# A change to a kernel

A Trainium2 kernel in raw Bass. Each change is traced through the code before it is run; then its result is given, and at the end why.

## The inputs

From the reference program:

~~~python
D_MODEL = 1024
BATCH = 1
SEQ = 256
DEPTH = 2
N_MIXERS = 3
D_FF = 2816
RMS_EPS = 1e-6
S5_WIDTH = D_MODEL
S5_GROUP = 16
S5_GROUPS = S5_WIDTH // S5_GROUP
S5_STATE = 64
S5_CHUNK = 128
S5_DT_MIN = 1e-3
S5_DT_MAX = 1e-1
SB_HEAD_DIM = 64
SB_HEADS = D_MODEL // SB_HEAD_DIM
SB_BLOCK = 128
LRU_WIDTH = D_MODEL
LRU_BLOCK_WIDTH = 256
LRU_BLOCKS = LRU_WIDTH // LRU_BLOCK_WIDTH
LRU_CONV = 4
LRU_C = 8.0
N_S5 = len(range(0, DEPTH, N_MIXERS))
N_SB = len(range(1, DEPTH, N_MIXERS))
N_LRU = len(range(2, DEPTH, N_MIXERS))
kernel_name = "hybrid_s5_stickbreak_rglru_macaron"
~~~

The reference program's inputs, by name, type and shape:

~~~text
x: float32 [1, 256, 1024]
ffn1_norm: float32 [2, 1024]
ffn1_w_in: float32 [2, 1024, 5632]
ffn1_w_out: float32 [2, 2816, 1024]
mix_norm: float32 [2, 1024]
ffn2_norm: float32 [2, 1024]
ffn2_w_in: float32 [2, 1024, 5632]
ffn2_w_out: float32 [2, 2816, 1024]
final_norm: float32 [1024]
s5_w_in: float32 [1, 1024, 1024]
s5_lam_re: float32 [1, 64, 64]
s5_lam_im: float32 [1, 64, 64]
s5_log_dt: float32 [1, 64]
s5_b_re: float32 [1, 64, 64, 16]
s5_b_im: float32 [1, 64, 64, 16]
s5_c_re: float32 [1, 64, 16, 64]
s5_c_im: float32 [1, 64, 16, 64]
s5_d: float32 [1, 1024]
s5_w_out: float32 [1, 1024, 2048]
sb_w_qkv: float32 [1, 1024, 3072]
sb_w_out: float32 [1, 1024, 1024]
lru_w_in: float32 [0, 1024, 2048]
lru_conv_w: float32 [0, 4, 1024]
lru_conv_b: float32 [0, 1024]
lru_w_a: float32 [0, 4, 256, 256]
lru_b_a: float32 [0, 4, 256]
lru_w_x: float32 [0, 4, 256, 256]
lru_b_x: float32 [0, 4, 256]
lru_lambda: float32 [0, 1024]
lru_w_out: float32 [0, 1024, 1024]
~~~

## The kernel

This version passes the check below. Parts that the changes do not touch are left out, as marked.

~~~python
import math
from contextlib import ExitStack
import concourse.bass as bass
from concourse import mybir
F32, F32R, BF16, I32 = mybir.dt.float32, mybir.dt.float32r, mybir.dt.bfloat16, mybir.dt.int32
ALU = mybir.AluOpType
ACT = mybir.ActivationFunctionType
P = 128
SEQ = 256
D = 1024
DF = 2816
KB = D // P
NF = DF // P
EPS = 1e-6
RAW = 3
RING = 4
FFN_UNITS = 3 * NF
S5_IN, S5_OUT = KB, 2 * KB
FFN_BASE = [0, FFN_UNITS + S5_IN + S5_OUT]
S5_BASE = FFN_UNITS
FFN_BASE += [FFN_BASE[1] + FFN_UNITS]
ATT_BASE = FFN_BASE[2] + FFN_UNITS
FFN_BASE += [ATT_BASE + 4 * KB]
UNITS = FFN_BASE[3] + FFN_UNITS
BODY = 4
TURNS = (NF - 2) // BODY
assert (NF - 2) % BODY == 0 and (3 * BODY) % RAW == 0 and (3 * BODY) % RING == 0
GROUP, STATE = 16, 64
PAIRS = 32
CH = 2 * GROUP
STEPS = 4
CHUNKS = SEQ // STEPS
QUARTERS = 4
QP = PAIRS // QUARTERS
HEAD = 64
NEG = -1e30
TWO_PI = 2 * math.pi
C1 = 6.28125
C2 = 2029 / 1048576
C3 = TWO_PI - C1 - C2
def gate_unit(base, f):
    return base + 3 * f - 1
def trunk(nc, x_in, gains, wstream, lam_re, lam_im, log_dt, b_re, b_im, c_re, c_im, skip, out):
    with ExitStack() as ctx:
        def sb(name, shape, dt=F32):
            return ctx.enter_context(nc.sbuf_tensor(name, shape, dt))
        def sem(name):
            return ctx.enter_context(nc.semaphore(name))
# ... lines 49 to 62 left out
        ident = sb("ident", [P, P])
        par = sb("par", [P, 20, PAIRS])
        par_i = sb("par_i", [P, PAIRS], I32)
        skip_col = sb("skip_col", [P, PAIRS])
        arena = sb("arena", [P, 26 * 1024])
        with nc.sbuf_tensor("low_part", [P, 4096], F32) as low:
# ... lines 69 to 72 left out
        toep = arena[:, 4096:8192].rearrange("p (a s) -> p a s", a=PAIRS)
        state_out = arena[:, 8192:16384].rearrange("p (r a s) -> p r a s", r=2, a=PAIRS)
        b_pow = arena[:, 16384:24576].rearrange("p (r a s) -> p r a s", r=2, a=PAIRS)
        c_zero = arena[:, 24576:26624].rearrange("p (r a s) -> p r a s", r=2, a=PAIRS)
        b_raw = arena[:, 0:1024].rearrange("p (r a h) -> p r a h", r=2, a=PAIRS)
        c_raw = arena[:, 1024:2048].rearrange("p (r a h) -> p r a h", r=2, a=PAIRS)
        prep_tmp = arena[:, 2048:4096].rearrange("p (r a s) -> p r a s", r=2, a=PAIRS)
        rot = arena[:, 16384:20480].rearrange("p (r a c) -> p r a c", r=2, a=PAIRS)
        rho = arena[:, 20480:22528].rearrange("p (a c) -> p a c", a=PAIRS)
        u = arena[:, 22528:24576].rearrange("p (a c) -> p a c", a=PAIRS)
        rot_tmp = arena[:, 24576:26624].rearrange("p (r a c) -> p r a c", r=2, a=PAIRS)
        skip_tmp = arena[:, 16384:20480].rearrange("p (a s) -> p a s", a=PAIRS)
        state = arena[:, 24576:25600].rearrange("p (k a c) -> p k a c", k=2, a=QP)
        pool_tmp = arena[:, 25600:26624].rearrange("p (k a c) -> p k a c", k=2, a=QP)
        mod = tmp[:, :, :, :].rearrange("p a b t -> p (a b t)").rearrange("p (k n) -> p k n", k=4)
# ... lines 88 to 102 left out
        acc = ctx.enter_context(nc.psum_tensor("acc", [P, 4, 512], F32))
        gu = ctx.enter_context(nc.psum_tensor("gu", [P, 2, 512], F32))
        mx = ctx.enter_context(nc.psum_tensor("mx", [P, 2, 512], F32))
# ... lines 106 to 108 left out
        gain_loaded, s5_loaded = sem("gain_loaded"), sem("s5_loaded")
# ... lines 110 to 114 left out
        gu_scaled, silu_ready, h_ready = sem("gu_scaled"), sem("silu_ready"), sem("h_ready")
        hhi_ready, hlo_ready = sem("hhi_ready"), sem("hlo_ready")
        const_ready, eps_ready = sem("const_ready"), sem("eps_ready")
        par_dve, par_act = sem("par_dve"), sem("par_act")
        matrices_ready, turned, kernels_done = sem("matrices_ready"), sem("turned"), sem("kernels_done")
        prep_dve, prep_act = sem("prep_dve"), sem("prep_act")
        rot_ready = sem("rot_ready")
# ... lines 122 to 134 left out
        def z_of(q):
            return u[:, QP * q:QP * (q + 1), :].rearrange("p a c -> p (a c)").rearrange(
                "p (j i h) -> p j i h", j=STEPS, i=4)
        def turned_z(q):
            return (gu, mx)[q // 2][:, q % 2, :].rearrange("p (j t c) -> p t c j", j=STEPS, t=2)
        def diagonal(t):
            return bass.AP(t.tensor, t.offset, [list(t.ap[0]), [256, 2], [1, P]])
        block = ctx.enter_context(nc.Block())
        def slot(ring, unit):
            return unit % ring
        @block.sync
        def _(sp):
            def load(unit, s, turn):
                if turn is not None:
                    sp.wait_ge(lo_ready, turn)
                sp.dma_start(raw[:, s, :], wstream[unit] if isinstance(unit, int)
                             else wstream[bass.ds(unit, 1)].rearrange("a p n -> (a p) n")).then_inc(raw_in[s], 16)
            for s in range(RAW):
                load(s, s, None)
                if s < 2:
                    sp.dma_start(x[:, 4 * s:4 * s + 4, :], x_in[:, 4 * s:4 * s + 4, :]).then_inc(x_loaded[s], 16)
            turns = UNITS // RAW
            with sp.Fori(1, turns) as i:
                for s in range(RAW):
                    load(RAW * i + s, s, RAW * i + (s - RAW + 1))
            for unit in range(RAW * turns, UNITS):
                load(unit, slot(RAW, unit), unit - RAW + 1)
            for d in range(KB):
                sp.wait_ge(y_ready, d + 1)
                sp.dma_start(out[:, d, :], g_out[:, d, :]).then_inc(stored, 16)
            sp.wait_ge(stored, 16 * KB)
        @block.scalar
        def _(act):
            def split_hi(unit, s_raw, s_ring, known=None):
                act.wait_ge(raw_in[s_raw], 16 * (known if known is not None else unit // RAW + 1))
                if not isinstance(unit, int) or unit >= RING:
                    act.wait_ge(unit_done, unit - RING + 1)
                act.activation(w_hi[:, s_ring, :], raw[:, s_raw, :], ACT.Copy).then_inc(hi_ready, 1)
            def split_after(done):
                if done + RING < UNITS:
                    n = done + RING
                    split_hi(n, n % RAW, n % RING)
            def silu(n, f):
                act.wait_ge(gu_scaled, NF * n + f + 1)
                act.activation(tmp[:, f % 2, 2, :], tmp[:, f % 2, 0, :], ACT.Silu).then_inc(silu_ready, 1)
            def round_h(n, f):
                act.wait_ge(h_ready, NF * n + f + 1)
                act.activation(h_hi[:, f % 2, :], tmp[:, f % 2, 3, :], ACT.Copy).then_inc(hhi_ready, 1)
# ... lines 183 to 190 left out
            def ffn_first(n, norm_index):
                root(norm_index)
                split_after(FFN_BASE[n])
                silu(n, 0)
                split_after(FFN_BASE[n] + 1)
                round_h(n, 0)
            def ffn_second(n):
                g = gate_unit(FFN_BASE[n], 1)
                split_after(g)
                silu(n, 1)
                split_after(g + 1)
                round_h(n, 1)
                split_after(g + 2)
            def ffn_turn(n, i):
                base = FFN_BASE[n]
                for m in range(BODY):
                    g0 = gate_unit(base, 2 + m)
                    f0 = NF * n + 2 + m
                    for k in range(3):
# ... lines 210 to 222 left out
                        act.activation(w_hi[:, n0 % RING, :], raw[:, n0 % RAW, :],
                                       ACT.Copy).then_inc(hi_ready, 1)
            def ffn_loop(n, first, last):
                with act.Fori(first, last) as i:
                    ffn_turn(n, i)
            def norm_block(n, d):
                if n == 0:
                    act.wait_ge(x_loaded[d // 4], 16)
                    act.wait_ge(gain_loaded, 16)
                else:
                    act.wait_ge(x_ready, KB * (n - 1) + d + 1)
                act.activation(g_hi[:, d, :], x[:, d, :], ACT.Copy,
                               scale=gain[:, n, d:d + 1]).then_inc(ghi_ready, 1)
                if d == 0:
                    if n:
                        act.wait_ge(sum_ready, n)
                    act.activation(ssq[:, :], x[:, d, :], ACT.Square).then_inc(sq_ready, 1)
                else:
                    if d >= 3:
                        act.wait_ge(sq_added, (KB - 1) * n + d - 2)
                    act.activation(tmp[:, d % 2, 0, :], x[:, d, :], ACT.Square).then_inc(sq_ready, 1)
            def norm(n):
                for d in range(KB):
                    norm_block(n, d)
            def s5_parameters():
                pr = lambda k: par[:, k, :]
                act.wait_ge(s5_loaded, 16 * 9)
                act.activation(pr(3), pr(2), ACT.Exp).then_inc(par_act, 1)
                act.wait_ge(par_dve, 1)
                act.activation(pr(6), pr(4), ACT.Exp).then_inc(par_act, 1)
                act.wait_ge(par_dve, 2)
                act.activation(pr(9), pr(7), ACT.Sin).then_inc(par_act, 1)
                act.activation(pr(10), pr(8), ACT.Sin).then_inc(par_act, 1)
            def s5_prepare():
                for k in range(1, 16, 2):
                    act.wait_ge(turned, k + 1)
                    act.activation(state_in[k // 8][:, 4 * (k % 8):4 * (k % 8) + 4, :],
                                   mx[:, 1, :].rearrange("p (a s) -> p a s", a=4), ACT.Copy).then_inc(prep_act, 1)
            def s5_mixer():
                b = S5_BASE
# ... lines 263 to 265 left out
                def gelu(q):
                    act.wait_ge(y_done, q + 1)
                    act.activation(z_of(q), acc[:, q, :].rearrange("p (i j h) -> p j i h", i=4, j=STEPS),
                                   ACT.Gelu_apprx_tanh).then_inc(z_ready, 1)
                def round_z(q):
                    act.wait_ge(z_turned, q + 1)
                    act.activation(m_hi[:, 2 * q:2 * q + 2, :].rearrange("p t (c j) -> p t c j", j=STEPS),
                                   turned_z(q), ACT.Copy).then_inc(m_hi_ready, 2)
# ... lines 274 to 340 left out
            def last_squares():
                for d in range(KB):
                    act.wait_ge(x_ready, 5 * KB + d + 1)
                    act.activation(squares_out[:, d, :], x[:, d, :], ACT.Square).then_inc(sq_ready, 1)
# ... lines 345 to 351 left out
            for unit in (2, 3):
                split_hi(unit, unit % RAW, unit % RING)
            ffn_first(0, 0)
            s5_parameters()
            ffn_second(0)
            ffn_loop(0, 0, PREP_TURN)
            s5_prepare()
            ffn_loop(0, PREP_TURN, TURNS)
            norm(1)
# ... lines 361 to 376 left out
        def _(dve):
            count = [0]
            def step(ins):
                count[0] += 1
                ins.then_inc(dve_step, 1)
                dve.wait_ge(dve_step, count[0])
            def split_lo(n):
                dve.wait_ge(hi_ready, n + 1)
                dve.tensor_tensor(w_lo[:, n % RING, :], raw[:, n % RAW, :], w_hi[:, n % RING, :].bitcast(F32),
                                  ALU.subtract).then_inc(lo_ready, 1)
            def split_after(done):
                if done + RING < UNITS:
                    split_lo(done + RING)
            def scale_gu(m, wait_units):
                dve.wait_ge(unit_done, wait_units)
                dve.tensor_tensor(tmp[:, m, 0:2, :], gu[:, m, :].rearrange("p (r t) -> p r t", r=2),
                                  rstd[:, :].unsqueeze(1).broadcast_to([P, 2, SEQ]), ALU.mult).then_inc(gu_scaled, 1)
# ... lines 394 to 401 left out
            def ffn_first(n, norm_index):
                root(norm_index)
                scale_gu(0, FFN_BASE[n] + 2)
                split_after(FFN_BASE[n])
                hidden(0, NF * n + 1)
                split_after(FFN_BASE[n] + 1)
            def ffn_second(n):
                g = gate_unit(FFN_BASE[n], 1)
                split_after(g)
                scale_gu(1, g + 2)
                split_after(g + 1)
                hidden(1, NF * n + 2)
                split_after(g + 2)
# ... lines 415 to 431 left out
            def ffn_loop(n, first, last):
                with dve.Fori(first, last) as i:
                    ffn_turn(n, i)
            def root(n):
                dve.wait_ge(root_ready, n + 1)
                dve.reciprocal(rstd[:, :], rstd[:, :]).then_inc(rstd_ready, 1)
                dve.wait_ge(rstd_ready, n + 1)
            def low_part(n, d):
                dve.wait_ge(ghi_ready, KB * n + d + 1)
                dve.scalar_tensor_tensor(g_lo[:, d, :], x[:, d, :], gain[:, n, d:d + 1], g_hi[:, d, :].bitcast(F32),
                                         ALU.mult, ALU.subtract).then_inc(g_ready, 1)
            def ffn_update(n, bank):
                if bank < 3:
                    dve.wait_ge(acc_ready, 3 * n + bank + 1)
                else:
                    dve.wait_ge(unit_done, FFN_BASE[n] + FFN_UNITS)
                two = x[:, 2 * bank:2 * bank + 2, :].rearrange("p k t -> p (k t)")
                dve.scalar_tensor_tensor(two, acc[:, bank, :], 0.5, two, ALU.mult, ALU.add).then_inc(x_ready, 2)
            def norm(n, layer):
                for bank in range(5):
                    if bank < 4:
                        ffn_update(layer, bank)
                    if bank:
                        dve.wait_ge(x_ready, KB * (n - 1) + 2 * bank)
                        low_part(n, 2 * bank - 2)
                        low_part(n, 2 * bank - 1)
            def s5_parameters():
                pr = lambda k: par[:, k, :]
                tt_ = lambda a, b_, c, op: dve.tensor_tensor(pr(a), pr(b_), pr(c), op)
                tt = lambda *o: step(tt_(*o))
                dve.wait_ge(par_act, 1)
                tt(4, 0, 3, ALU.mult)
                tt_(5, 1, 3, ALU.mult).then_inc(par_dve, 1)
                dve.wait_ge(par_dve, 1)
                step(dve.tensor_scalar(par_i[:, :], pr(5), 1 / TWO_PI, None, ALU.mult))
                step(dve.tensor_copy(pr(11), par_i[:, :]))
                step(dve.scalar_tensor_tensor(pr(7), pr(11), -C1, pr(5), ALU.mult, ALU.add))
                step(dve.scalar_tensor_tensor(pr(7), pr(11), -C2, pr(7), ALU.mult, ALU.add))
                step(dve.scalar_tensor_tensor(pr(7), pr(11), -C3, pr(7), ALU.mult, ALU.add))
                step(dve.tensor_scalar(pr(7), pr(7), 0.5, None, ALU.mult))
                step(dve.scalar_tensor_tensor(pr(8), pr(7), -1.0, pr(7), ALU.mult, ALU.max))
                dve.tensor_scalar(pr(8), pr(8), -1.0, math.pi / 2, ALU.mult, ALU.add).then_inc(par_dve, 1)
                dve.wait_ge(par_dve, 2)
                dve.wait_ge(par_act, 4)
                step(dve.scalar_tensor_tensor(pr(13), pr(9), 2.0, pr(10), ALU.mult, ALU.mult))
                tt(11, 9, 9, ALU.mult)
                step(dve.tensor_scalar(pr(12), pr(11), -2.0, 1.0, ALU.mult, ALU.add))
                tt(14, 6, 12, ALU.mult)
                tt(15, 6, 13, ALU.mult)
                tt(3, 0, 0, ALU.mult)
                tt(4, 1, 1, ALU.mult)
                tt(3, 3, 4, ALU.add)
                step(dve.reciprocal(pr(3), pr(3)))
                step(dve.tensor_scalar(pr(5), pr(14), -1.0, None, ALU.add))
                tt(7, 5, 0, ALU.mult)
                tt(8, 15, 1, ALU.mult)
                tt(9, 15, 0, ALU.mult)
                tt(10, 5, 1, ALU.mult)
                tt(7, 7, 8, ALU.add)
                tt(9, 9, 10, ALU.subtract)
                tt(16, 7, 3, ALU.mult)
                tt(17, 9, 3, ALU.mult)
                for _ in range(2):
                    tt(7, 12, 12, ALU.mult)
                    tt(8, 13, 13, ALU.mult)
                    step(dve.scalar_tensor_tensor(pr(9), pr(12), 2.0, pr(13), ALU.mult, ALU.mult))
                    tt(12, 7, 8, ALU.subtract)
                    step(dve.tensor_copy(pr(13), pr(9)))
                tt(18, 6, 6, ALU.mult)
                tt_(19, 18, 18, ALU.mult).then_inc(par_dve, 1)
            def s5_prepare():
                for k in range(0, 16, 2):
                    dve.wait_ge(turned, k + 1)
                    dve.tensor_copy(state_in[k // 8][:, 4 * (k % 8):4 * (k % 8) + 4, :],
                                    mx[:, 0, :].rearrange("p (a s) -> p a s", a=4)).then_inc(prep_dve, 1)
                for k in range(8):
                    dve.wait_ge(kernels_done, k + 1)
                    src = mx[0:CH, k % 2, :].rearrange("p (a s) -> p a s", a=4)
                    for j in range(STEPS):
                        last = dve.tensor_copy(toep[CH * j:CH * (j + 1), 4 * k:4 * k + 4, CH * j:P],
                                               src[:, :, 0:P - CH * j])
                    last.then_inc(prep_dve, 1)
            def s5_scale_u(q):
                dve.wait_ge(unit_done, S5_BASE + 2 * q + 2)
                if q == 0:
                    dve.wait_ge(rot_ready, 1)
                for j in range(STEPS):
                    for i in range(4):
                        src = acc[CH * i:CH * (i + 1), q, :].rearrange("p (t c j) -> p t c j", t=2, j=STEPS)[:, :, :, j]
                        r = rstd[CH * i:CH * (i + 1), :].rearrange("p (c j) -> p c j", j=STEPS)[:, :, j]
                        dst = u[CH * j:CH * (j + 1), QP * q:QP * (q + 1), :].rearrange(
                            "p (t i) c -> p t i c", t=2)[:, :, i, :]
                        last = dve.tensor_tensor(dst, src, r.unsqueeze(1).broadcast_to([CH, 2, CHUNKS]), ALU.mult)
                last.then_inc(u_ready, 1)
# ... lines 526 to 599 left out
            def attention():
# ... lines 601 to 646 left out
                for cb in range(KB):
                    dve.wait_ge(unit_done, b + 3 * KB + cb + 1)
                    dve.tensor_tensor(x[:, cb, :], x[:, cb, :], gu[:, cb % 2, 0:SEQ], ALU.add).then_inc(x_ready, 1)
                    if cb:
                        low_part(5, cb - 1)
# ... lines 652 to 660 left out
            split_lo(2)
            split_lo(3)
            ffn_first(0, 0)
            s5_parameters()
            ffn_second(0)
            ffn_loop(0, 0, PREP_TURN)
            s5_prepare()
# ... lines 668 to 690 left out
        def _(pe):
# ... lines 692 to 724 left out
            def ffn_first(n, norm_index):
                if n:
                    pe.wait_ge(gu_scaled, NF * n - 1)
                if n == 1:
                    pe.wait_ge(mix_read, KB - 1)
                if n == 3:
                    pe.wait_ge(x_ready, 5 * KB - 1)
                two_units(gu[:, 0, :], FFN_BASE[n], g_ready, KB * norm_index, g_hi, g_lo)
                squares(norm_index)
            def ffn_second(n):
                g = gate_unit(FFN_BASE[n], 1)
                if n:
                    pe.wait_ge(gu_scaled, NF * n)
                if n == 1:
                    pe.wait_ge(mix_read, KB)
                if n == 3:
                    pe.wait_ge(x_ready, 5 * KB)
                pe.wait_ge(lo_ready, g + 1)
                column_unit(gu[:, 1, 0:SEQ], g % RING)
                pe.wait_ge(lo_ready, g + 2)
                column_unit(gu[:, 1, SEQ:2 * SEQ], (g + 1) % RING)
                pe.wait_ge(lo_ready, g + 3)
                pe.wait_ge(hlo_ready, NF * n + 1)
                down_unit((g + 2) % RING, 0, first=True)
            def ffn_loop(n, first, last):
                base = FFN_BASE[n]
                with pe.Fori(first, last) as i:
                    for m in range(BODY):
                        g0 = gate_unit(base, 2 + m)
                        f0 = NF * n + 2 + m
                        pe.wait_ge(gu_scaled, BODY * i + (f0 - 1))
                        pe.wait_ge(lo_ready, 3 * BODY * i + (g0 + 1))
                        column_unit(gu[:, m % 2, 0:SEQ], g0 % RING)
                        pe.wait_ge(lo_ready, 3 * BODY * i + (g0 + 2))
                        column_unit(gu[:, m % 2, SEQ:2 * SEQ], (g0 + 1) % RING)
                        pe.wait_ge(lo_ready, 3 * BODY * i + (g0 + 3))
                        pe.wait_ge(hlo_ready, BODY * i + f0)
                        down_unit((g0 + 2) % RING, (m + 1) % 2)
# ... lines 763 to 767 left out
            def s5_prepare():
                pe.wait_ge(matrices_ready, 1)
                pe.wait_ge(const_ready, 1)
                for k in range(16):
                    if k >= 2:
                        pe.wait_ge((prep_dve, prep_act)[k % 2], k // 2)
                    for a in range(4):
                        mm = pe.transpose(mx[:, k % 2, P * a:P * (a + 1)], b_pow[:, k // 8, 4 * (k % 8) + a, :],
                                          ident[:, :])
                    mm.then_inc(turned, 1)
                for k in range(8):
                    if k == 0:
                        pe.wait_ge(prep_dve, 8)
                    elif k == 1:
                        pe.wait_ge(prep_act, 8)
                    else:
                        pe.wait_ge(prep_dve, 8 + k - 1)
                    for a in range(4):
                        pair = 4 * k + a
                        for r in range(2):
                            pe.matmul(mx[0:CH, k % 2, P * a:P * a + CH], b_pow[:, r, pair, 3 * CH:4 * CH],
                                      c_zero[:, r, pair, :], start=r == 0, stop=r == 1)
                        for r in range(2):
                            mm = pe.matmul(mx[0:CH, k % 2, P * a + CH:P * (a + 1)], b_pow[:, r, pair, 3 * CH:4 * CH],
                                           state_out[:, r, pair, 0:3 * CH], start=r == 0, stop=r == 1)
                    mm.then_inc(kernels_done, 1)
            def s5_inflow(q):
                pe.wait_ge(u_ready, q + 1)
                if q >= 2:
                    pe.wait_ge(inflow_read, q - 1)
                bank = (gu, mx)[q % 2]
                for a in range(QP):
                    for r in range(2):
                        mm = pe.matmul(bank[:, r, CHUNKS * a:CHUNKS * (a + 1)], state_in[r][:, QP * q + a, :],
                                       u[:, QP * q + a, :], start=True, stop=True)
                mm.then_inc(inflow_done, 1)
                for a in range(QP):
                    pe.matmul(y_of(q, a), u[:, QP * q + a, :], toep[:, QP * q + a, :],
                              start=a % 4 == 0, stop=False, skip_group_check=True)
            def y_of(q, a):
                rows = slice(CHUNKS * (a // 4), CHUNKS * (a // 4 + 1))
                return acc[rows, q, P * (a % 4):P * (a % 4 + 1)]
# ... lines 810 to 825 left out
                def project(k):
                    pe.wait_ge(lo_ready, b + k + 1)
                    column_unit(acc[:, k // 2, SEQ * (k % 2):SEQ * (k % 2 + 1)], (b + k) % RING)
# ... lines 829 to 969 left out
        def _(pool):
            count = [0]
            def step(ins):
                count[0] += 1
                ins.then_inc(pool_step, 1)
                pool.wait_ge(pool_step, count[0])
            def norm(n):
                for d in range(1, KB):
                    pool.wait_ge(sq_ready, KB * n + d + 1)
                    if d > 1:
                        pool.wait_ge(sq_added, (KB - 1) * n + d - 1)
                    pool.tensor_tensor(ssq[:, :], ssq[:, :], tmp[:, d % 2, 0, :], ALU.add).then_inc(sq_added, 1)
                pool.wait_ge(sq_added, (KB - 1) * (n + 1))
                pool.sem_inc(ssq_ready, 1)
            def halves(fn):
                for g2 in range(2):
                    fn(slice(STATE * g2, STATE * (g2 + 1)), slice(GROUP * g2, GROUP * (g2 + 1)))
            def times(dst_re, dst_im, re, im, l_re, l_im, t, conj):
                tt = pool.tensor_tensor
                step(tt(t[0], re, l_re, ALU.mult))
                step(tt(t[1], im, l_im, ALU.mult))
                step(tt(dst_re, t[0], t[1], ALU.add if conj else ALU.subtract))
                step(tt(t[0], im, l_re, ALU.mult))
                step(tt(t[1], re, l_im, ALU.mult))
                step(tt(dst_im, t[0], t[1], ALU.subtract if conj else ALU.add))
            def s5_matrices():
                pool.wait_ge(s5_loaded, 16 * 9)
                pool.wait_ge(par_dve, 3)
                wide = lambda k, n: par[:, k, :].unsqueeze(2).broadcast_to([P, PAIRS, n])
                t = [prep_tmp[:, r, :, 0:GROUP] for r in range(2)]
                base_b = [b_pow[:, r, :, 3 * CH:4 * CH] for r in range(2)]
                for r in range(2):
                    step(pool.tensor_tensor(t[0], b_raw[:, r], wide(16, GROUP), ALU.mult))
                    step(pool.tensor_tensor(t[1], b_raw[:, 1 - r], wide(17, GROUP), ALU.mult))
                    halves(lambda rows, cols: step(pool.tensor_tensor(
                        base_b[r][rows, :, cols], t[0][rows], t[1][rows], (ALU.subtract, ALU.add)[r])))
                    halves(lambda rows, cols: step(pool.tensor_scalar(
                        c_zero[rows, r, :, cols], c_raw[rows, r], (1.0, -1.0)[r], None, ALU.mult)))
                t = [prep_tmp[:, r] for r in range(2)]
                l_re, l_im = wide(14, CH), wide(15, CH)
                for j in (2, 1, 0):
                    blk = [[b_pow[:, r, :, CH * k:CH * (k + 1)] for r in range(2)] for k in (j, j + 1)]
                    times(*blk[0], *blk[1], l_re, l_im, t, False)
                for j in range(STEPS):
                    dst = [state_out[:, r, :, CH * j:CH * (j + 1)] for r in range(2)]
                    src = [state_out[:, r, :, CH * (j - 1):CH * j] if j else c_zero[:, r] for r in range(2)]
                    times(*dst, *src, l_re, l_im, t, True)
            def s5_tables():
                pool.wait_ge(prep_dve, 16)
                pool.wait_ge(prep_act, 8)
                wide = lambda k, n: par[:, k, :].unsqueeze(2).broadcast_to([P, PAIRS, n])
                step(pool.tensor_tensor(skip_tmp, ident[:, :].unsqueeze(1).broadcast_to([P, PAIRS, P]),
                                        skip_col[:, :].unsqueeze(2).broadcast_to([P, PAIRS, P]), ALU.mult))
                step(pool.tensor_tensor(toep, toep, skip_tmp, ALU.add))
                step(pool.memset(rot[:, 0, :, 0:1], 1.0))
                step(pool.memset(rot[:, 1, :, 0:1], 0.0))
                step(pool.tensor_scalar(rho, par[:, 19, :].unsqueeze(2).broadcast_to([P, PAIRS, CHUNKS]), 1.0, None,
                                        ALU.mult))
                step(pool.memset(rho[:, :, 0:1], 0.0))
                n = 1
                while n < CHUNKS:
                    t = [rot_tmp[:, r, :, 0:n] for r in range(2)]
                    times(rot[:, 0, :, n:2 * n], rot[:, 1, :, n:2 * n], rot[:, 0, :, 0:n], rot[:, 1, :, 0:n],
                          wide(12, n), wide(13, n), t, False)
                    n *= 2
                    if n < CHUNKS:
                        t = [rot_tmp[:, r, :, 0] for r in range(2)]
                        s_ = rot_tmp[:, 0, :, 1]
                        step(pool.tensor_tensor(t[0], par[:, 12, :], par[:, 12, :], ALU.mult))
                        step(pool.tensor_tensor(t[1], par[:, 13, :], par[:, 13, :], ALU.mult))
                        step(pool.tensor_tensor(s_, par[:, 12, :], par[:, 13, :], ALU.mult))
                        step(pool.tensor_tensor(par[:, 12, :], t[0], t[1], ALU.subtract))
                        step(pool.tensor_scalar(par[:, 13, :], s_, 2.0, None, ALU.mult))
            def s5_imaginary(q):
# ... lines 1044 to 1050 left out
                pool.tensor_tensor(state[:, 1, :, 1:CHUNKS], pool_tmp[:, 0, :, 0:CHUNKS - 1],
                                   pool_tmp[:, 1, :, 0:CHUNKS - 1], ALU.add).then_inc(imag_ready, 1)
                pool.wait_ge(imag_ready, q + 1)
            def attention_masks():
                pool.wait_ge(x_ready, 2 * KB)
                step(pool.memset(nones, -1.0))
                step(pool.memset(keep, 1.0))
                step(pool.memset(big, 0.0))
                step(pool.affine_select(out=ntri, in_=nones, compare_op=ALU.is_ge, fill=0.0, base=0,
                                        pattern=[[-1, P]], channel_multiplier=1))
                step(pool.affine_select(out=keep, in_=keep, compare_op=ALU.is_gt, fill=0.0, base=0,
                                        pattern=[[1, P]], channel_multiplier=-1))
                step(pool.affine_select(out=big, in_=big, compare_op=ALU.is_gt, fill=NEG, base=0,
                                        pattern=[[1, P]], channel_multiplier=-1))
                step(pool.tensor_copy(ident_b, ident[:, :]))
                pool.tensor_copy(big_b, big).then_inc(att_const, 1)
            step(pool.memset(ident[:, :], 0.0))
            step(pool.affine_select(out=ident[:, :], in_=ident[:, :], compare_op=ALU.not_equal, fill=1.0, base=0,
                                    pattern=[[-1, P]], channel_multiplier=1))
            pool.memset(ones[:, :], 1.0).then_inc(const_ready, 1)
            norm(0)
            for dst, src in ((par[:, 0, :], lam_re), (par[:, 1, :], lam_im),
                             (par[0:STATE, 2, :], log_dt[0:1, :].broadcast_to([STATE, PAIRS])),
                             (par[STATE:P, 2, :], log_dt[1:2, :].broadcast_to([STATE, PAIRS])),
                             (b_raw[:, 0], b_re), (b_raw[:, 1], b_im), (c_raw[:, 0], c_re), (c_raw[:, 1], c_im),
                             (skip_col[:, :], skip)):
                pool.dma_start(dst, src).then_inc(s5_loaded, 16)
            step(pool.memset(b_pow[:, :, :, 3 * CH:4 * CH], 0.0))
            step(pool.memset(c_zero, 0.0))
            step(pool.memset(toep, 0.0))
            s5_matrices()
            pool.sem_inc(matrices_ready, 1)
            s5_tables()
# ... lines 1084 to 1089 left out
            attention_masks()
            for n in (3, 4, 5):
                norm(n)
PREP_TURN = 4
def lay_out(a):
    import numpy as np
    stream = np.empty((UNITS, P, D), np.float32)
    at = [0]
    def put(block):
        stream[at[0]] = block
        at[0] += 1
    def columns(w, c):
        put(w[:, P * c:P * (c + 1)].reshape(KB, P, P).transpose(1, 0, 2).reshape(P, D))
    def ffn(w_in, w_out):
        for f in range(NF):
            columns(w_in, f)
            columns(w_in, NF + f)
            if f:
                put(w_out[P * (f - 1):P * f])
        put(w_out[P * (NF - 1):])
    ffn(a["ffn1_w_in"][0], a["ffn1_w_out"][0])
    for c in range(KB):
        columns(a["s5_w_in"][0], c)
    for c in range(KB):
        columns(a["s5_w_out"][0], c)
        columns(a["s5_w_out"][0], KB + c)
    ffn(a["ffn2_w_in"][0], a["ffn2_w_out"][0])
    ffn(a["ffn1_w_in"][1], a["ffn1_w_out"][1])
    qkv = a["sb_w_qkv"][0]
    for k in range(KB):
        put(qkv[P * k:P * (k + 1), 2 * D:])
    for c in range(KB):
        columns(qkv, c)
        columns(qkv, KB + c)
    for c in range(KB):
        columns(a["sb_w_out"][0], c)
    ffn(a["ffn2_w_in"][1], a["ffn2_w_out"][1])
    def block_vector(g):
        return g.reshape(KB, P).T
    def states(m):
        m = m.reshape(PAIRS, 2, STATE, *m.shape[2:])
        return m.transpose(1, 2, 0, *range(3, m.ndim)).reshape(P, PAIRS, *m.shape[3:])
    gains = np.stack([block_vector(g) for g in (
        a["ffn1_norm"][0], a["mix_norm"][0], a["ffn2_norm"][0], a["ffn1_norm"][1], a["mix_norm"][1],
        a["ffn2_norm"][1], a["final_norm"])], axis=1)
    return {
        "x_in": a["x"][0].T.reshape(KB, P, SEQ).transpose(1, 0, 2),
        "gains": gains,
        "wstream": stream,
        "lam_re": states(a["s5_lam_re"][0]),
        "lam_im": states(a["s5_lam_im"][0]),
        "log_dt": a["s5_log_dt"][0].reshape(PAIRS, 2).T,
        "b_re": states(a["s5_b_re"][0]),
        "b_im": states(a["s5_b_im"][0]),
        "c_re": states(a["s5_c_re"][0].transpose(0, 2, 1)),
        "c_im": states(a["s5_c_im"][0].transpose(0, 2, 1)),
        "skip": np.concatenate([a["s5_d"][0].reshape(PAIRS, CH).T] * STEPS),
    }
def kernel(**inputs):
# ... lines 1149 to 1153 left out
    for name, a in lay_out({k: np.asarray(v) for k, v in inputs.items()}).items():
        a = np.ascontiguousarray(a)
        arrays[f"{name}_dram"] = a
        args.append(nc.dram_tensor(f"{name}_dram", a.shape, mybir.dt.from_np(a.dtype), kind="ExternalInput").ap())
    out = nc.dram_tensor("out_dram", (P, KB, SEQ), F32, kind="ExternalOutput").ap()
# ... lines 1159 to 1162 left out
~~~

## The check

Each version is built for the chip and then run in the instruction-level simulator with its race detector on. The run must end, and the outputs must be finite and agree with the reference within bounds. A version can fail by a data race, a semaphore race, a deadlock, NaN or inf, wrong values, a read of memory that it has not written, or a refusal by the build. The simulator fills memory that was never written with NaN and refuses most reads of bytes that still belong to an earlier tile.

## Change 1, to the kernel above

~~~diff
--- before.py
+++ after.py
@@ -76,12 +76,14 @@
         c_zero = arena[:, 24576:26624].rearrange("p (r a s) -> p r a s", r=2, a=PAIRS)
         b_raw = arena[:, 0:1024].rearrange("p (r a h) -> p r a h", r=2, a=PAIRS)
         c_raw = arena[:, 1024:2048].rearrange("p (r a h) -> p r a h", r=2, a=PAIRS)
-        prep_tmp = arena[:, 2048:4096].rearrange("p (r a s) -> p r a s", r=2, a=PAIRS)
+        prep_tmp = [low[:, 2048 * k:2048 * k + 2048].rearrange("p (a j h) -> p a j h", a=PAIRS, j=STEPS)
+                    for k in range(2)]
+        powers = arena[:, 2048:2560].rearrange("p (w r a k) -> p w r a k", w=2, r=2, a=PAIRS)
+        skip_diag = arena[0:CH, 2560:3584].rearrange("p (a c) -> p a c", a=PAIRS)
         rot = arena[:, 16384:20480].rearrange("p (r a c) -> p r a c", r=2, a=PAIRS)
         rho = arena[:, 20480:22528].rearrange("p (a c) -> p a c", a=PAIRS)
         u = arena[:, 22528:24576].rearrange("p (a c) -> p a c", a=PAIRS)
         rot_tmp = arena[:, 24576:26624].rearrange("p (r a c) -> p r a c", r=2, a=PAIRS)
-        skip_tmp = arena[:, 16384:20480].rearrange("p (a s) -> p a s", a=PAIRS)
         state = arena[:, 24576:25600].rearrange("p (k a c) -> p k a c", k=2, a=QP)
         pool_tmp = arena[:, 25600:26624].rearrange("p (k a c) -> p k a c", k=2, a=QP)
         mod = tmp[:, :, :, :].rearrange("p a b t -> p (a b t)").rearrange("p (k n) -> p k n", k=4)
@@ -115,7 +117,7 @@
         gu_scaled, silu_ready, h_ready = sem("gu_scaled"), sem("silu_ready"), sem("h_ready")
         hhi_ready, hlo_ready = sem("hhi_ready"), sem("hlo_ready")
         const_ready, eps_ready = sem("const_ready"), sem("eps_ready")
-        par_dve, par_act = sem("par_dve"), sem("par_act")
+        par_ready, par_act = sem("par_ready"), sem("par_act")
         matrices_ready, turned, kernels_done = sem("matrices_ready"), sem("turned"), sem("kernels_done")
         prep_dve, prep_act = sem("prep_dve"), sem("prep_act")
         rot_ready = sem("rot_ready")
@@ -153,6 +155,12 @@
                 load(s, s, None)
                 if s < 2:
                     sp.dma_start(x[:, 4 * s:4 * s + 4, :], x_in[:, 4 * s:4 * s + 4, :]).then_inc(x_loaded[s], 16)
+            for dst, src in ((par[:, 0, :], lam_re), (par[:, 1, :], lam_im),
+                             (par[0:STATE, 2, :], log_dt[0:1, :].broadcast_to([STATE, PAIRS])),
+                             (par[STATE:P, 2, :], log_dt[1:2, :].broadcast_to([STATE, PAIRS])),
+                             (b_raw[:, 0], b_re), (b_raw[:, 1], b_im), (c_raw[:, 0], c_re), (c_raw[:, 1], c_im),
+                             (skip_col[:, :], skip)):
+                sp.dma_start(dst, src).then_inc(s5_loaded, 16)
             turns = UNITS // RAW
             with sp.Fori(1, turns) as i:
                 for s in range(RAW):
@@ -244,13 +252,15 @@
             def norm(n):
                 for d in range(KB):
                     norm_block(n, d)
-            def s5_parameters():
+            def s5_time_steps():
                 pr = lambda k: par[:, k, :]
                 act.wait_ge(s5_loaded, 16 * 9)
                 act.activation(pr(3), pr(2), ACT.Exp).then_inc(par_act, 1)
-                act.wait_ge(par_dve, 1)
+            def s5_exponentials():
+                pr = lambda k: par[:, k, :]
+                act.wait_ge(par_ready, 1)
                 act.activation(pr(6), pr(4), ACT.Exp).then_inc(par_act, 1)
-                act.wait_ge(par_dve, 2)
+                act.wait_ge(par_ready, 2)
                 act.activation(pr(9), pr(7), ACT.Sin).then_inc(par_act, 1)
                 act.activation(pr(10), pr(8), ACT.Sin).then_inc(par_act, 1)
             def s5_prepare():
@@ -352,8 +362,9 @@
             for unit in (2, 3):
                 split_hi(unit, unit % RAW, unit % RING)
             ffn_first(0, 0)
-            s5_parameters()
+            s5_time_steps()
             ffn_second(0)
+            s5_exponentials()
             ffn_loop(0, 0, PREP_TURN)
             s5_prepare()
             ffn_loop(0, PREP_TURN, TURNS)
@@ -455,55 +466,13 @@
                         dve.wait_ge(x_ready, KB * (n - 1) + 2 * bank)
                         low_part(n, 2 * bank - 2)
                         low_part(n, 2 * bank - 1)
-            def s5_parameters():
-                pr = lambda k: par[:, k, :]
-                tt_ = lambda a, b_, c, op: dve.tensor_tensor(pr(a), pr(b_), pr(c), op)
-                tt = lambda *o: step(tt_(*o))
-                dve.wait_ge(par_act, 1)
-                tt(4, 0, 3, ALU.mult)
-                tt_(5, 1, 3, ALU.mult).then_inc(par_dve, 1)
-                dve.wait_ge(par_dve, 1)
-                step(dve.tensor_scalar(par_i[:, :], pr(5), 1 / TWO_PI, None, ALU.mult))
-                step(dve.tensor_copy(pr(11), par_i[:, :]))
-                step(dve.scalar_tensor_tensor(pr(7), pr(11), -C1, pr(5), ALU.mult, ALU.add))
-                step(dve.scalar_tensor_tensor(pr(7), pr(11), -C2, pr(7), ALU.mult, ALU.add))
-                step(dve.scalar_tensor_tensor(pr(7), pr(11), -C3, pr(7), ALU.mult, ALU.add))
-                step(dve.tensor_scalar(pr(7), pr(7), 0.5, None, ALU.mult))
-                step(dve.scalar_tensor_tensor(pr(8), pr(7), -1.0, pr(7), ALU.mult, ALU.max))
-                dve.tensor_scalar(pr(8), pr(8), -1.0, math.pi / 2, ALU.mult, ALU.add).then_inc(par_dve, 1)
-                dve.wait_ge(par_dve, 2)
-                dve.wait_ge(par_act, 4)
-                step(dve.scalar_tensor_tensor(pr(13), pr(9), 2.0, pr(10), ALU.mult, ALU.mult))
-                tt(11, 9, 9, ALU.mult)
-                step(dve.tensor_scalar(pr(12), pr(11), -2.0, 1.0, ALU.mult, ALU.add))
-                tt(14, 6, 12, ALU.mult)
-                tt(15, 6, 13, ALU.mult)
-                tt(3, 0, 0, ALU.mult)
-                tt(4, 1, 1, ALU.mult)
-                tt(3, 3, 4, ALU.add)
-                step(dve.reciprocal(pr(3), pr(3)))
-                step(dve.tensor_scalar(pr(5), pr(14), -1.0, None, ALU.add))
-                tt(7, 5, 0, ALU.mult)
-                tt(8, 15, 1, ALU.mult)
-                tt(9, 15, 0, ALU.mult)
-                tt(10, 5, 1, ALU.mult)
-                tt(7, 7, 8, ALU.add)
-                tt(9, 9, 10, ALU.subtract)
-                tt(16, 7, 3, ALU.mult)
-                tt(17, 9, 3, ALU.mult)
-                for _ in range(2):
-                    tt(7, 12, 12, ALU.mult)
-                    tt(8, 13, 13, ALU.mult)
-                    step(dve.scalar_tensor_tensor(pr(9), pr(12), 2.0, pr(13), ALU.mult, ALU.mult))
-                    tt(12, 7, 8, ALU.subtract)
-                    step(dve.tensor_copy(pr(13), pr(9)))
-                tt(18, 6, 6, ALU.mult)
-                tt_(19, 18, 18, ALU.mult).then_inc(par_dve, 1)
             def s5_prepare():
-                for k in range(0, 16, 2):
+                def copy_turned(k):
                     dve.wait_ge(turned, k + 1)
                     dve.tensor_copy(state_in[k // 8][:, 4 * (k % 8):4 * (k % 8) + 4, :],
                                     mx[:, 0, :].rearrange("p (a s) -> p a s", a=4)).then_inc(prep_dve, 1)
+                for k in range(0, 8, 2):
+                    copy_turned(k)
                 for k in range(8):
                     dve.wait_ge(kernels_done, k + 1)
                     src = mx[0:CH, k % 2, :].rearrange("p (a s) -> p a s", a=4)
@@ -511,6 +480,8 @@
                         last = dve.tensor_copy(toep[CH * j:CH * (j + 1), 4 * k:4 * k + 4, CH * j:P],
                                                src[:, :, 0:P - CH * j])
                     last.then_inc(prep_dve, 1)
+                for k in range(8, 16, 2):
+                    copy_turned(k)
             def s5_scale_u(q):
                 dve.wait_ge(unit_done, S5_BASE + 2 * q + 2)
                 if q == 0:
@@ -661,7 +632,6 @@
             split_lo(2)
             split_lo(3)
             ffn_first(0, 0)
-            s5_parameters()
             ffn_second(0)
             ffn_loop(0, 0, PREP_TURN)
             s5_prepare()
@@ -768,29 +738,43 @@
             def s5_prepare():
                 pe.wait_ge(matrices_ready, 1)
                 pe.wait_ge(const_ready, 1)
-                for k in range(16):
-                    if k >= 2:
-                        pe.wait_ge((prep_dve, prep_act)[k % 2], k // 2)
+                def turn(k):
                     for a in range(4):
                         mm = pe.transpose(mx[:, k % 2, P * a:P * (a + 1)], b_pow[:, k // 8, 4 * (k % 8) + a, :],
                                           ident[:, :])
                     mm.then_inc(turned, 1)
                 for k in range(8):
-                    if k == 0:
-                        pe.wait_ge(prep_dve, 8)
-                    elif k == 1:
-                        pe.wait_ge(prep_act, 8)
+                    if k >= 2:
+                        pe.wait_ge((prep_dve, prep_act)[k % 2], k // 2)
+                    turn(k)
+                for k in range(8):
+                    if k == 1:
+                        pe.wait_ge(prep_act, 4)
                     else:
-                        pe.wait_ge(prep_dve, 8 + k - 1)
+                        pe.wait_ge(prep_dve, 4 + max(k - 1, 0))
                     for a in range(4):
                         pair = 4 * k + a
                         for r in range(2):
                             pe.matmul(mx[0:CH, k % 2, P * a:P * a + CH], b_pow[:, r, pair, 3 * CH:4 * CH],
-                                      c_zero[:, r, pair, :], start=r == 0, stop=r == 1)
+                                      c_zero[:, r, pair, :], start=r == 0, stop=False, skip_group_check=True)
                         for r in range(2):
-                            mm = pe.matmul(mx[0:CH, k % 2, P * a + CH:P * (a + 1)], b_pow[:, r, pair, 3 * CH:4 * CH],
-                                           state_out[:, r, pair, 0:3 * CH], start=r == 0, stop=r == 1)
+                            pe.matmul(mx[0:CH, k % 2, P * a + CH:P * (a + 1)], b_pow[:, r, pair, 3 * CH:4 * CH],
+                                      state_out[:, r, pair, 0:3 * CH], start=r == 0, stop=r == 1,
+                                      skip_group_check=True)
+                    mm = pe.matmul(mx[0:CH, k % 2, :].rearrange("p (a s) -> p a s", a=4)[:, :, 0:CH],
+                                   ident[0:CH, 0:CH], skip_diag[:, 4 * k:4 * k + 4, :], start=False, stop=True,
+                                   skip_group_check=True)
                     mm.then_inc(kernels_done, 1)
+                for k in range(8, 16):
+                    if k == 8:
+                        pe.wait_ge(prep_dve, 11)
+                    elif k % 2 == 0:
+                        pe.wait_ge(prep_dve, 8 + k // 2)
+                    elif k == 9:
+                        pe.wait_ge(prep_dve, 12)
+                    else:
+                        pe.wait_ge(prep_act, k // 2)
+                    turn(k)
             def s5_inflow(q):
                 pe.wait_ge(u_ready, q + 1)
                 if q >= 2:
@@ -992,35 +976,75 @@
                 step(tt(t[0], im, l_re, ALU.mult))
                 step(tt(t[1], re, l_im, ALU.mult))
                 step(tt(dst_im, t[0], t[1], ALU.subtract if conj else ALU.add))
+            def s5_parameters():
+                pr = lambda k: par[:, k, :]
+                tt_ = lambda a, b_, c, op: pool.tensor_tensor(pr(a), pr(b_), pr(c), op)
+                tt = lambda *o: step(tt_(*o))
+                pool.wait_ge(par_act, 1)
+                tt(4, 0, 3, ALU.mult)
+                tt_(5, 1, 3, ALU.mult).then_inc(par_ready, 1)
+                pool.wait_ge(par_ready, 1)
+                step(pool.tensor_scalar(par_i[:, :], pr(5), 1 / TWO_PI, None, ALU.mult))
+                step(pool.tensor_copy(pr(11), par_i[:, :]))
+                for k, c in enumerate((C1, C2, C3)):
+                    step(pool.tensor_scalar(pr(7), pr(11), c, None, ALU.mult))
+                    tt(5, 5, 7, ALU.subtract)
+                step(pool.tensor_scalar(pr(7), pr(5), 0.5, None, ALU.mult))
+                step(pool.tensor_scalar(pr(8), pr(7), -1.0, None, ALU.mult))
+                tt(8, 8, 7, ALU.max)
+                pool.tensor_scalar(pr(8), pr(8), -1.0, math.pi / 2, ALU.mult, ALU.add).then_inc(par_ready, 1)
+                pool.wait_ge(par_ready, 2)
+                pool.wait_ge(par_act, 4)
+                tt(13, 9, 10, ALU.mult)
+                step(pool.tensor_scalar(pr(13), pr(13), 2.0, None, ALU.mult))
+                tt(11, 9, 9, ALU.mult)
+                step(pool.tensor_scalar(pr(12), pr(11), -2.0, 1.0, ALU.mult, ALU.add))
+                tt(14, 6, 12, ALU.mult)
+                tt(15, 6, 13, ALU.mult)
+                tt(3, 0, 0, ALU.mult)
+                tt(4, 1, 1, ALU.mult)
+                tt(3, 3, 4, ALU.add)
+                step(pool.tensor_scalar(pr(5), pr(14), -1.0, None, ALU.add))
+                t = [pr(7), pr(8)]
+                times(pr(16), pr(17), pr(5), pr(15), pr(0), pr(1), t, True)
+                tt(16, 16, 3, ALU.divide)
+                tt(17, 17, 3, ALU.divide)
+                for w, k, at, first in ((0, 16, STEPS - 1, -1), (1, 14, 0, 1)):
+                    for r in range(2):
+                        step(pool.tensor_copy(powers[:, w, r, :, at], pr(k + r)))
+                    for _ in range(STEPS - 1):
+                        src, dst = ([powers[:, w, r, :, j] for r in range(2)] for j in (at, at + first))
+                        times(*dst, *src, pr(14), pr(15), t, False)
+                        at += first
+                for _ in range(2):
+                    tt(7, 12, 12, ALU.mult)
+                    tt(8, 13, 13, ALU.mult)
+                    tt(9, 12, 13, ALU.mult)
+                    tt(12, 7, 8, ALU.subtract)
+                    step(pool.tensor_scalar(pr(13), pr(9), 2.0, None, ALU.mult))
+                tt(18, 6, 6, ALU.mult)
+                tt(19, 18, 18, ALU.mult)
             def s5_matrices():
-                pool.wait_ge(s5_loaded, 16 * 9)
-                pool.wait_ge(par_dve, 3)
-                wide = lambda k, n: par[:, k, :].unsqueeze(2).broadcast_to([P, PAIRS, n])
-                t = [prep_tmp[:, r, :, 0:GROUP] for r in range(2)]
-                base_b = [b_pow[:, r, :, 3 * CH:4 * CH] for r in range(2)]
+                tt = pool.tensor_tensor
+                each = lambda raw_: raw_.unsqueeze(2).broadcast_to([P, PAIRS, STEPS, GROUP])
+                power = lambda w, r: powers[:, w, r].unsqueeze(3).broadcast_to([P, PAIRS, STEPS, GROUP])
+                step(pool.tensor_scalar(c_raw[:, 1], c_raw[:, 1], -1.0, None, ALU.mult))
                 for r in range(2):
-                    step(pool.tensor_tensor(t[0], b_raw[:, r], wide(16, GROUP), ALU.mult))
-                    step(pool.tensor_tensor(t[1], b_raw[:, 1 - r], wide(17, GROUP), ALU.mult))
-                    halves(lambda rows, cols: step(pool.tensor_tensor(
-                        base_b[r][rows, :, cols], t[0][rows], t[1][rows], (ALU.subtract, ALU.add)[r])))
-                    halves(lambda rows, cols: step(pool.tensor_scalar(
-                        c_zero[rows, r, :, cols], c_raw[rows, r], (1.0, -1.0)[r], None, ALU.mult)))
-                t = [prep_tmp[:, r] for r in range(2)]
-                l_re, l_im = wide(14, CH), wide(15, CH)
-                for j in (2, 1, 0):
-                    blk = [[b_pow[:, r, :, CH * k:CH * (k + 1)] for r in range(2)] for k in (j, j + 1)]
-                    times(*blk[0], *blk[1], l_re, l_im, t, False)
-                for j in range(STEPS):
-                    dst = [state_out[:, r, :, CH * j:CH * (j + 1)] for r in range(2)]
-                    src = [state_out[:, r, :, CH * (j - 1):CH * j] if j else c_zero[:, r] for r in range(2)]
-                    times(*dst, *src, l_re, l_im, t, True)
+                    halves(lambda rows, cols: step(pool.tensor_copy(c_zero[rows, r, :, cols], c_raw[rows, r])))
+                for w, src, dst in ((0, b_raw, b_pow), (1, c_raw, state_out)):
+                    dst = dst.rearrange("p r a (j c) -> p r a j c", j=STEPS)
+                    for r in range(2):
+                        step(tt(prep_tmp[0], each(src[:, r]), power(w, 0), ALU.mult))
+                        step(tt(prep_tmp[1], each(src[:, 1 - r]), power(w, 1), ALU.mult))
+                        op = (ALU.subtract, ALU.add)[(r + w) % 2]
+                        halves(lambda rows, cols: step(tt(dst[rows, r, :, :, cols], prep_tmp[0][rows],
+                                                          prep_tmp[1][rows], op)))
+                step(pool.tensor_tensor(skip_diag, ident[0:CH, 0:CH].unsqueeze(1).broadcast_to([CH, PAIRS, CH]),
+                                        skip_col[0:CH, :].unsqueeze(2).broadcast_to([CH, PAIRS, CH]), ALU.mult))
             def s5_tables():
                 pool.wait_ge(prep_dve, 16)
                 pool.wait_ge(prep_act, 8)
                 wide = lambda k, n: par[:, k, :].unsqueeze(2).broadcast_to([P, PAIRS, n])
-                step(pool.tensor_tensor(skip_tmp, ident[:, :].unsqueeze(1).broadcast_to([P, PAIRS, P]),
-                                        skip_col[:, :].unsqueeze(2).broadcast_to([P, PAIRS, P]), ALU.mult))
-                step(pool.tensor_tensor(toep, toep, skip_tmp, ALU.add))
                 step(pool.memset(rot[:, 0, :, 0:1], 1.0))
                 step(pool.memset(rot[:, 1, :, 0:1], 0.0))
                 step(pool.tensor_scalar(rho, par[:, 19, :].unsqueeze(2).broadcast_to([P, PAIRS, CHUNKS]), 1.0, None,
@@ -1069,15 +1093,11 @@
                                     pattern=[[-1, P]], channel_multiplier=1))
             pool.memset(ones[:, :], 1.0).then_inc(const_ready, 1)
             norm(0)
-            for dst, src in ((par[:, 0, :], lam_re), (par[:, 1, :], lam_im),
-                             (par[0:STATE, 2, :], log_dt[0:1, :].broadcast_to([STATE, PAIRS])),
-                             (par[STATE:P, 2, :], log_dt[1:2, :].broadcast_to([STATE, PAIRS])),
-                             (b_raw[:, 0], b_re), (b_raw[:, 1], b_im), (c_raw[:, 0], c_re), (c_raw[:, 1], c_im),
-                             (skip_col[:, :], skip)):
-                pool.dma_start(dst, src).then_inc(s5_loaded, 16)
-            step(pool.memset(b_pow[:, :, :, 3 * CH:4 * CH], 0.0))
-            step(pool.memset(c_zero, 0.0))
-            step(pool.memset(toep, 0.0))
+            s5_parameters()
+            pool.memset(b_pow, 0.0)
+            pool.memset(c_zero, 0.0)
+            pool.memset(toep, 0.0)
+            step(pool.memset(state_out, 0.0))
             s5_matrices()
             pool.sem_inc(matrices_ready, 1)
             s5_tables()
@@ -1090,7 +1110,7 @@
             attention_masks()
             for n in (3, 4, 5):
                 norm(n)
-PREP_TURN = 4
+PREP_TURN = 2
 def lay_out(a):
     import numpy as np
     stream = np.empty((UNITS, P, D), np.float32)
~~~

### Trace

1. The hunks, in order.
 - Views: `prep_tmp` moves to `low`; `powers` (arena 2048:2560) and `skip_diag` (arena 2560:3584, 32 partitions) are new; `skip_tmp` goes.
 - `par_dve` becomes `par_ready`.
 - The nine parameter DMAs move from Pool to SP, counted on `s5_loaded`.
 - ScalarE: `s5_parameters` splits into `s5_time_steps` and `s5_exponentials`.
 - VectorE loses the parameter block; its copies from `mx` go 0,2,4,6, then eight kernels, then 8..14.
 - PE: turns 0..7, kernels with an added skip matmul and `skip_group_check=True`, then turns 8..15.
 - Pool: parameters, power tables, rebuilt matrices; the add of the skip to `toep` goes; four memsets.
 - `PREP_TURN` is 2.

2. Spaces. `powers` needs 2*2*32*4 = 512 floats, `skip_diag` 32*32 = 1024, and both end below `toep` at 4096. `b_raw` and `c_raw` end at 2048. Each `prep_tmp` half is 32*4*16 = 2048 floats, together all 4096 of `low`. Whether tensors later share the bytes of `low` is decided in left-out lines; that stays open.

3. Loads. Nine DMAs add 144 to `s5_loaded`, and ScalarE waits for `16 * 9`, the full total, so sharing one semaphore is harmless. Pool lost its own wait on `s5_loaded`. Can it read `par` early? Its first use follows `pool.wait_ge(par_act, 1)`, incremented after ScalarE waited for 144. That also covers `b_raw`, `c_raw` and `skip_col`.

4. Parameter handshake. Pool writes 4 with a step, then 5 with `par_ready` 1. ScalarE reads 4 into 6 while Pool writes 11, 7, 5 and 8; none is 4 or 6. At `par_ready` 2 ScalarE reads 7 and 8, and Pool waits for `par_act` 4, which is 1+1+2. Nothing Pool awaits here depends on VectorE, so ScalarE waiting after `ffn_second(0)` makes no cycle in the printed lines.

5. Parameter arithmetic. Subtracting n*C1, n*C2, n*C3 from 5 gives the old reduced angle; half goes to 7, and 8 is pi/2 - |half|. `times(pr(16), pr(17), pr(5), pr(15), pr(0), pr(1), t, True)` gives 5*0 + 15*1 and 15*0 - 5*1, the old numerators; division by 3 replaces the reciprocal. Same coefficients.

6. Powers and matrices. For w=0 the index runs 3,2,1,0, starting from 16/17 and multiplying by lambda: old block 3 is the base, block 2 is once lambda, and so on. For w=1 index 0 is lambda and index 3 lambda^4. With `c_raw[:, 1]` negated, w=1 r=0 adds cr*pr + (-ci)*pi, and r=1 has -ci*pr - cr*pi, equal to the conjugate recurrence. For w=0 the operators are subtract, then add. The off-half columns must be zero: `memset(b_pow)` and `memset(state_out)` supply that. The operands have three free dimensions, [32, 4, 16], with zero steps only in sources.

7. Memsets. Three have no wait; the fourth is stepped. Each Q7 core takes its share of the four memsets in order on its own 16 partitions. Completion of the fourth on every core therefore follows the other three, so this suspicion closes.

8. Counts in `s5_prepare`. Turns 2..7 wait for `prep_dve`/`prep_act` 1,1,2,2,3,3. Kernel 0 needs copy 6 out of bank 0: `prep_dve` 4. Kernel 1 needs `prep_act` 4. Kernel 2 waits for 5, kernel 7 for 10. Turn 8 reuses bank 0 after kernel 6 was copied: 4+7 = 11, as written. Turn 9 needs kernel 7: 12. Turn 10 needs 8+5 = 13, turn 14 needs 15; turn 11 needs `prep_act` 5, turn 15 needs 7. Final counts are 16 and 8, matching `s5_tables`, so `rot` overwrites `b_pow` only after all turns. No deadlock or bank overlap appears. PE's use of `PREP_TURN` is in left-out lines.

9. The skip term. Formerly `toep` received ident times `skip_col` over all 128 rows. Each block `toep[CH*j.., .., CH*j..]` copies `src` from column 0, so adding the diagonal to the lag-0 columns of `mx` would place it on all four diagonal blocks. The operand `ident[0:CH, 0:CH]` with `skip_diag[:, 4k:4k+4, :]` gives 32 by (4,32), matching the output view. Both inputs are ready through `const_ready` and `matrices_ready`. The intended placement is right.

10. Does that matmul add? It has `start=False`, and its targets are columns P*a..P*a+31 of bank `mx[:, k%2]`, partitions 0..31, one quadrant. Take k=0.
 - a=0, lag 0, r=0, start: clears the bits, writes columns 0..31, sets their bits.
 - r=1: adds.
 - a=0, lags 1..3, r=0: `start=r == 0` is true, in the same bank and quadrant. The Trainium skill's PSUM page says such a matmul clears the bits, not the data, over the whole 2 KiB bank on the quadrants written. Bits of 0..31 are now clear; only 32..127 are set.
 - r=1: adds on 32..127.
 - a=1 starts at 128 and at 160 and clears everything again; a=2 likewise.
 - a=3 starts at 384, then at 416. The last start clears 384..415; then only 416..511 are set.

11. The closing matmul therefore meets clear bits on 0..31, 128..159, 256..287 and 384..415: every column it addresses. With the bit clear, a matmul without start overwrites. The lag-0 sums of b and c are replaced by the bare skip diagonal. Could the earlier groups have been safe? Yes, before this change: each two-matmul group finished before the next start, and data survives a bit clear. Only the reopened accumulation is broken. `skip_group_check=True` changes no flag of `start`, and removes a check that might have objected.

12. Middle and last trips. k=4 and k=7 repeat the same starts in banks 0 and 1. All 32 pairs lose their lag-0 kernel. VectorE copies it into the four diagonal blocks of `toep`, and `s5_inflow` multiplies it into y. The values are finite, since skip is loaded data. The size of the loss depends on the drawn b, c and the time steps, so a loose bound could hide it; the high/low split of operands suggests a close comparison.

13. Ranking. The lost lag-0 term is certain on every schedule. The aliasing of `low` is only an unseen possibility. Waits, counts and initialisation close. The forecast is finite outputs that disagree with the reference, because the skip matmul overwrites where it should add.

Verdict before the run: it gives wrong values (chance of passing: 14 in 100).

### Result

The version was refused by the build.

~~~text
AssertionError: tensor_tensor on nc.gpsimd: max with in0 dt.float32, in1 dt.float32 and out dt.float32 has no Pool-engine datapath: with a floating-point out the Pool engine runs only pow, or add, subtract and mult on floating-point inputs (neuron-cc: NCC_IBIR766 "the Pool engine only supports pow/add/subtract/mult for float TensorTensor", or NCC_IXCG966 / NCC_IXCG083 when in0 is a 32- or 64-bit integer); use nc.vector.tensor_tensor
  line 1096, in _: s5_parameters()
  line 994, in s5_parameters: tt(8, 8, 7, ALU.max)
  line 982, in <lambda>: tt = lambda *o: step(tt_(*o))
  line 981, in <lambda>: tt_ = lambda a, b_, c, op: pool.tensor_tensor(pr(a), pr(b_), pr(c), op)
~~~

## Trying a fix

The message says that a float `tensor_tensor` on `nc.gpsimd` may run only pow, add, subtract or mult. Line 994, `tt(8, 8, 7, ALU.max)`, reaches it through the lambdas on 982 and 981; moving `s5_parameters` to Pool set it off. `tt(16, 16, 3, ALU.divide)` and the line for 17 have the same slip. This repair uses cos(half) without an absolute value, and a reciprocal. With a quarter angle in 8, ScalarE's second Sin gives s and cos(half) = 1 - 2*s*s. Raising 3 to a stored -1 gives the reciprocal. Both keep the work on Pool. The build stopped before the fault of steps 10 and 11 could show. There, one start per bank, at `a == 0 and r == 0`, keeps the single closing skip matmul: every other first write finds a clear bit and overwrites.

~~~diff
--- before.py
+++ after.py
@@ -757,8 +757,9 @@
                         for r in range(2):
                             pe.matmul(mx[0:CH, k % 2, P * a:P * a + CH], b_pow[:, r, pair, 3 * CH:4 * CH],
-                                      c_zero[:, r, pair, :], start=r == 0, stop=False, skip_group_check=True)
+                                      c_zero[:, r, pair, :], start=a == 0 and r == 0, stop=False,
+                                      skip_group_check=True)
                         for r in range(2):
                             pe.matmul(mx[0:CH, k % 2, P * a + CH:P * (a + 1)], b_pow[:, r, pair, 3 * CH:4 * CH],
-                                      state_out[:, r, pair, 0:3 * CH], start=r == 0, stop=r == 1,
+                                      state_out[:, r, pair, 0:3 * CH], start=False, stop=r == 1,
                                       skip_group_check=True)
                     mm = pe.matmul(mx[0:CH, k % 2, :].rearrange("p (a s) -> p a s", a=4)[:, :, 0:CH],
@@ -991,9 +992,9 @@
                     tt(5, 5, 7, ALU.subtract)
                 step(pool.tensor_scalar(pr(7), pr(5), 0.5, None, ALU.mult))
-                step(pool.tensor_scalar(pr(8), pr(7), -1.0, None, ALU.mult))
-                tt(8, 8, 7, ALU.max)
-                pool.tensor_scalar(pr(8), pr(8), -1.0, math.pi / 2, ALU.mult, ALU.add).then_inc(par_ready, 1)
+                pool.tensor_scalar(pr(8), pr(7), 0.5, None, ALU.mult).then_inc(par_ready, 1)
                 pool.wait_ge(par_ready, 2)
                 pool.wait_ge(par_act, 4)
+                tt(8, 10, 10, ALU.mult)
+                step(pool.tensor_scalar(pr(10), pr(8), -2.0, 1.0, ALU.mult, ALU.add))
                 tt(13, 9, 10, ALU.mult)
                 step(pool.tensor_scalar(pr(13), pr(13), 2.0, None, ALU.mult))
@@ -1008,6 +1009,8 @@
                 t = [pr(7), pr(8)]
                 times(pr(16), pr(17), pr(5), pr(15), pr(0), pr(1), t, True)
-                tt(16, 16, 3, ALU.divide)
-                tt(17, 17, 3, ALU.divide)
+                step(pool.memset(pr(10), -1.0))
+                tt(3, 3, 10, ALU.pow)
+                tt(16, 16, 3, ALU.mult)
+                tt(17, 17, 3, ALU.mult)
                 for w, k, at, first in ((0, 16, STEPS - 1, -1), (1, 14, 0, 1)):
                     for r in range(2):
~~~

Every float `tensor_tensor` in the moved block now uses mult, add, subtract or pow, which the message allows, and the handshake still counts `par_ready` 2 and `par_act` 4. One start per bank leaves the lag-0 bits set, so the skip matmul adds. Risks are the numerics of pow, Pool forms that the build has not reached yet, and the unseen overlap of `low` with other tensors. These weigh less than the closed faults, so a pass is likelier than not. Chance of passing: 70 in 100.

The patched version passed the check.

The run confirms that the patched version builds and agrees with the reference; it was not run on a chip. The patch cures the refusal, keeps `s5_parameters` on Pool and adds no wait between engines. It gives up the direct Sin for cos(half), now 1 - 2*s*s, and the divisions, now products with a power of -1. No run tested the start flags alone, so that hunk is not proven on its own.

## Why change 1 failed

The rule comes from the build's message: which `tensor_tensor` operations exist depends on the engine and on the output's type. Before the change, the larger of -half and half was taken by a `scalar_tensor_tensor` on VectorE, and the inverse by `dve.reciprocal`, so neither fell under Pool's limit. The builder stopped at the first violation, which hid the two divisions behind it.

Nor could the skip matmul show its result. Its rule is that a start clears the written-bits of the whole bank on the quadrants it writes, so an accumulation left open across another start there overwrites. No run showed this fault by itself.

On a chip. The build refuses this version, so no program exists and nothing reaches a chip.

The trace in hindsight. Step 5 failed: it checked only the algebra, with "half goes to 7, and 8 is pi/2 - |half|" and "division by 3 replaces the reciprocal", and did not ask whether Pool has these operations. The printed code gave the cue: arithmetic was moved from VectorE to Pool, while the printed Pool `tensor_tensor` calls of the passing kernel use only mult, add and subtract. `ALU.max` and `ALU.divide` were new to that engine.

Steps 10 and 11 found a second fault, which the patched version mends together with the first. The build stopped before it could show, so the wrong values they predict were never seen in a run. Step 13 called the loss certain without considering that a build refusal comes before any value.

Step 4 says that "Nothing Pool awaits here depends on VectorE", which is false: ScalarE increments `par_act` only after `ffn_first(0, 0)` and then after `ffn_second(0)`, and `silu` in both waits for `gu_scaled` from VectorE. The printed lines still make no cycle, because Pool's parameter block needs nothing that VectorE does after `ffn_second(0)`, and up to there VectorE waits for nothing from that block, not even through ScalarE.

To carry over. When float arithmetic moves from VectorE to Pool, check each `tensor_tensor` operation against the four that this builder's message allows there (pow, add, subtract, mult), max and divide above all, before tracing the algebra.
